# A change to a kernel

A Trainium2 kernel in raw Bass. Each change is traced through the code before it is run; then its result is given, and at the end why.

## The inputs

From the reference program:

~~~python
D_MODEL = 1024
BATCH = 1
SEQ = 1024
DEPTH = 1
DEC_BATCH = 8
DEC_SEQ = 8
PAST_LEN = 4096
PAGE_SIZE = 128
HEAD_DIM = 64
A_HEADS = 6
A_WIDTH = A_HEADS * HEAD_DIM
A_DECAY_LORA = 64
A_ICLR_LORA = 64
A_GATE_LORA = 128
A_GN_EPS = 64e-5
A_COLS = 3 * A_WIDTH + A_DECAY_LORA + A_ICLR_LORA + A_GATE_LORA
SB_HEADS = 4
SB_WIDTH = SB_HEADS * HEAD_DIM
SB_COLS = 3 * SB_WIDTH
SB_BIAS_INIT = -8.0
DIL_GROUPS = ((128, 1), (512, 4), (2048, 16))
DIL_HEADS_PER_GROUP = 2
DIL_HEADS = DIL_HEADS_PER_GROUP * len(DIL_GROUPS)
DIL_WIDTH = DIL_HEADS * HEAD_DIM
DIL_OUT_WIDTH = DIL_HEADS_PER_GROUP * HEAD_DIM
DIL_COLS = 3 * DIL_WIDTH
ALIBI_MAX_EXP = 8.0
N_BRANCHES = 3
GATE_COLS = N_BRANCHES * D_MODEL
IN_COLS = A_COLS + SB_COLS + DIL_COLS + GATE_COLS
D_FF = ((8 * D_MODEL // 3 + 127) // 128) * 128
CONV_WIDTH = 3
Q_BLOCK = 128
NORM_EPS = 1e-6
kernel_name = "hybrid_rwkv7_stickbreak_dilated_decoder_step"
~~~

The reference program's inputs, by name, type and shape:

~~~text
x_prompt: float32 [1, 1024, 1024]
x_sample: float32 [8, 8, 1024]
cache_sb_k: float32 [1, 320, 128, 4, 64]
cache_sb_v: float32 [1, 320, 128, 4, 64]
page_table: int32 [8, 32]
cache_win0: float32 [1, 8, 128, 2, 2, 64]
cache_win1: float32 [1, 8, 512, 2, 2, 64]
cache_win2: float32 [1, 8, 2048, 2, 2, 64]
state_wkv: float32 [1, 8, 6, 64, 64]
state_shift: float32 [1, 8, 1024]
state_conv: float32 [1, 8, 2, 5632]
norm_mix: float32 [1, 1024]
w_in: float32 [1, 1024, 6400]
rwkv_mu: float32 [1, 1408]
rwkv_w0: float32 [1, 384]
rwkv_w2: float32 [1, 64, 384]
rwkv_a0: float32 [1, 384]
rwkv_a2: float32 [1, 64, 384]
rwkv_g2: float32 [1, 128, 384]
rwkv_k_k: float32 [1, 384]
rwkv_k_a: float32 [1, 384]
rwkv_r_k: float32 [1, 6, 64]
rwkv_ln_w: float32 [1, 384]
rwkv_ln_b: float32 [1, 384]
sb_bias: float32 [1, 4]
w_branch_a: float32 [1, 384, 1024]
w_branch_b: float32 [1, 256, 1024]
w_branch_c: float32 [1, 128, 1024]
w_out: float32 [1, 1024, 1024]
norm_ffn: float32 [1, 1024]
w_up: float32 [1, 1024, 5632]
conv_w: float32 [1, 3, 5632]
conv_b: float32 [1, 5632]
w_down: float32 [1, 2816, 1024]
norm_final: float32 [1024]
~~~

## The kernel

This version passes the check below. Parts that the changes do not touch are left out, as marked.

~~~python
from contextlib import ExitStack, contextmanager
import numpy as np
import concourse.bass as bass
from concourse import mybir
ALU = mybir.AluOpType
ACT = mybir.ActivationFunctionType
AX = mybir.AxisListType
F32, F32R, I32 = mybir.dt.float32, mybir.dt.float32r, mybir.dt.int32
P = 128
D = 1024
KT = D // P
SEQ, NB, NQ = 1024, 8, 8
TS = NB * NQ
T = SEQ + TS
TP = T + NB
HD = 64
AH, AW = 6, 384
AT = 11
GATE_TILE, IN_TILES = 26, 50
PAIRS = 3
# ... lines 21 to 29 left out
CHUNK = 64
NU = SEQ // CHUNK + 1
LEVELS = 6
CH = ((0, 384), (384, 352), (736, 352))
# ... lines 34 to 97 left out
def high(eng, dst, src):
    return eng.tensor_copy(dst.bitcast(F32R), src)
def low(eng, dst, x, xh):
    return eng.tensor_tensor(dst.bitcast(F32R), x, xh, ALU.subtract)
def product(nc, out, w, x, start, stop):
    (wh, wl), (xh, xl) = ((t.bitcast(F32R) for t in pair) for pair in (w, x))
    nc.tensor.matmul(out, wh, xl, start=start, stop=False)
    nc.tensor.matmul(out, wh, xh, start=False, stop=False)
    return nc.tensor.matmul(out, wl, xh, start=False, stop=stop)
# ... lines 107 to 109 left out
def semaphores(g, made=()):
    made = list(made)
    def sem(name):
        made.append(g.nc.alloc_semaphore(name))
        return made[-1]
    g.sem = sem
    yield
    g.nc.clear_and_free_semaphores(made)
    g.nc.all_engine_barrier()
def build(nc, a, outs, scratch):
    with ExitStack() as ctx:
        g = Tensors()
        g.nc, g.a, g.o, g.dr = nc, a, outs, scratch
        sb = lambda name, shape, dt=F32: ctx.enter_context(nc.sbuf_tensor(name, shape, dt))
        g.ps = ctx.enter_context(nc.psum_tensor("ps", [P, 8, 512], F32))
# ... lines 125 to 130 left out
        g.inv = sb("inv", [P, TP])
        c0 = PROWS["conv_b"][0]
        g.cb = g.par[:, c0:c0 + UT]
        g.col = lambda name, i: g.par[:, PROWS[name][0] + i:PROWS[name][0] + i + 1]
        tensor = lambda name, shape: nc.sbuf_tensor(name, shape, F32)
        g.pj = nc.dram_tensor("scr_pj", (IN_TILES - AT, P, T), F32, kind="Internal").ap()
        with tensor("o", [P, 6, T]) as g.branches:
            g.oa, g.ob, g.oc = g.branches[:, 0:3, :], g.branches[:, 3:5, :], g.branches[:, 5, :]
            with tensor("aux", [P, 3, P]) as g.aux:
                g.blk, g.tri, g.untri = (g.aux[:, i, :] for i in range(3))
                with tensor("pa", [P, AT, T]) as g.pa:
                    flat = g.pa[:, :, :].rearrange("p k t -> p (k t)")
                    g.qb, g.qc = g.pa[:, 0:6, :], g.pa[:, 0:9, :]
                    g.kvt = flat[:, 6 * T:6 * T + 9 * 512].rearrange("p (j n) -> p j n", n=512)
                    g.over = flat[:, 6 * T + 9 * 512:]
# ... lines 146 to 151 stand in the diff
                        g.bonus = nc.dram_tensor("scr_bn", (PAIRS, P, T), F32, kind="Internal").ap()
                        with semaphores(g), tensor("xl_a", [P, KT, TP]) as g.xl, tensor("xh_a", [P, KT, TP]) as g.xh:
                            g.s_xs = [g.sem(f"s_xs{i}") for i in range(5)]
                            g.s_ls = g.sem("s_ls")
                            stage_load(g)
                            a_project(g)
                        with semaphores(g):
                            with ExitStack() as inner:
                                delta(g, inner)
                            a_finish(g)
                    with semaphores(g):
# ... lines 163 to 174 stand in the diff
    NJ = NT + 1
    RX, RG = len(g.s_xs), 2
    tokens = lambda j: P if j < NT else TS
    with ExitStack() as ctx:
        sb = lambda name, shape, dt=F32: ctx.enter_context(nc.sbuf_tensor(f"ld_{name}", shape, dt))
        prow = sb("prow", [NPROW, P])
        cwrow = sb("cwrow", [UT, 3, P])
        crow = g.avt[0:2 * NB, :, :].rearrange("p k t -> p (k t)")[:, 0:2 * FF]
# ... lines 183 to 188 left out
        room = g.pa[:, :, :].rearrange("p k t -> p (k t)")
        xrow = room[:, 0:NJ * D].rearrange("p (i d) -> p i d", d=D)
        shrow = room[0:NB, NJ * D:(NJ + 1) * D]
        last = g.branches[0:NB + 1, 5, 0:D]
        xt = g.branches[:, 0:5, :].rearrange("p a t -> p (a t)")[:, 0:RX * D].rearrange("p (i k n) -> p i k n", i=RX, n=P)
        names = ("row", "par", "xt", "xc", "xg", "h", "l", "pt", "pc", "z", "ss", "mean", "root", "inv", "bt", "bc", "nl", "lt",
# ... lines 195 to 198 left out
        with nc.Block() as block:
            @block.sync
            def _(eng):
                def load(dst, src, sem, count):
                    eng.dma_start(dst, src).then_inc(s[sem], 16)
# ... lines 204 to 216 left out
                for j in range(NJ):
                    n = tokens(j)
                    eng.wait_ge(s["xc"], 2 * (j + 1))
                    eng.dma_start(g.dr["xt"][:, :, j * P:j * P + n], xt[:, j % RX, :, 0:n]).then_inc(g.s_xs[j % RX], 16)
                eng.wait_ge(s["lc"], 2)
                eng.dma_start(g.o["shift_prompt"][0], last[0:1, :]).then_inc(g.s_ls, 16)
                eng.dma_start(g.o["shift_sample"][0], last[1:1 + NB, :]).then_inc(g.s_ls, 16)
            @block.tensor
            def _(eng):
                eng.wait_ge(s["row"], 16 * rows[0])
                nc.tensor.transpose(g.ps[:, 4, 0:NPROW], prow[:, :], g.ident[0:NPROW, 0:NPROW]).then_inc(s["pt"], 1)
                for j in range(NJ):
                    n = tokens(j)
                    eng.wait_ge(s_x[j], 16)
                    for h in range(2):
# ... lines 232 to 239 left out
                        mm.then_inc(s["xt"], 1)
# ... lines 241 to 267 left out
            def _(eng):
# ... lines 269 to 272 left out
                for j in range(NJ):
# ... lines 274 to 276 left out
                    for h in range(2):
                        u = 2 * j + h
                        eng.wait_ge(s["xt"], u + 1)
                        if j >= RX:
                            eng.wait_ge(g.s_xs[j % RX], 16)
# ... lines 282 to 284 left out
                    nc.scalar.copy(g.xh[:, :, j * P:j * P + n].bitcast(F32R), xg[:, j % RG, :, 0:n]).then_inc(s["h"], 1)
# ... lines 286 to 291 left out
            def _(eng):
                eng.memset(ss[:, :], 1.0).then_inc(s["z"], 1)
                eng.memset(g.inv[:, T:TP], 1.0).then_inc(s["z"], 1)
                for j in range(NJ):
                    n = tokens(j)
                    eng.wait_ge(s["h"], j + 1)
                    low(eng, g.xl[:, :, j * P:j * P + n], xg[:, j % RG, :, 0:n], g.xh[:, :, j * P:j * P + n]).then_inc(s["l"], 1)
                eng.wait_ge(s["ph"], 1)
                low(eng, g.xl[:, :, T:TP], prev[:, :, :], g.xh[:, :, T:TP]).then_inc(s["l"], 1)
            @block.vector
            def _(eng):
# ... lines 303 to 306 left out
                for j in range(NJ):
# ... lines 308 to 312 left out
                    for h in range(2):
                        u = 2 * j + h
                        eng.wait_ge(s["xt"], u + 1)
# ... lines 316 to 328 left out
                high(eng, g.xh[:, :, T:TP], prev[:, :, :]).then_inc(s["ph"], 1)
# ... lines 330 to 344 left out
def a_project(g):
    nc, a, pa, V_ = g.nc, g.a, g.pa, g.nc.vector
    w = a["w_in"][0].rearrange("(k p) f -> p k f", p=P)
    R, K, V, LWA = 0, 3, 6, 9
    NJ = SEQ // P + 1
# ... lines 350 to 353 left out
    with ExitStack() as ctx:
        sb = lambda name, shape, dt=F32: ctx.enter_context(nc.sbuf_tensor(name, shape, dt))
        wt = sb("ap_wt", [P, KT, P])
        wl, wh = sb("ap_wl", [P, 2, KT, P]), sb("ap_wh", [P, 2, KT, P])
# ... lines 358 to 377 left out
        with nc.Block() as block:
            @block.sync
            def _(eng):
                for t in range(IN_TILES):
                    if t:
                        eng.wait_ge(s["ws"], t)
                    eng.dma_start(wt[:, :, :], w[:, :, t * P:(t + 1) * P]).then_inc(s["w"], 16)
# ... lines 385 to 391 left out
            def _(eng):
                for t in range(IN_TILES):
                    eng.wait_ge(s["wh"], t + 1)
                    low(eng, wl[:, t % 2], wt[:, :, :], wh[:, t % 2]).then_inc(s["ws"], 1)
            @block.tensor
            def _(eng):
# ... lines 398 to 402 left out
                def bonus(p, c, b):
# ... lines 404 to 454 left out
                for t in range(IN_TILES):
                    b = t % 2
                    eng.wait_ge(s["ws"], t + 1)
# ... lines 458 to 466 left out
            def _(eng):
                def sigmoid(p, half, c, b):
                    c0, n = TILES[c]
                    dst, par = ((ld, "rwkv_w0"), (g.av[:, p, :], "rwkv_a0"))[half]
                    eng.wait_ge(s["lo"], 6 * p + 3 * half + c + 1)
                    nc.scalar.activation(dst[:, c0:c0 + n], g.ps[:, 6 + b, 0:n], ACT.Sigmoid, bias=g.col(par, p)).then_inc(s["lx"], 1)
                def prepare(p, k):
# ... lines 474 to 481 left out
                    elif k == 2:
# ... lines 483 to 487 left out
                        nc.scalar.activation(e0, pa[:, K + p, :], ACT.Square, scale=g.col("rwkv_k_k", p)).then_inc(s["kk"], 1)
# ... lines 489 to 504 left out
                    elif k == 7:
                        eng.wait_ge(s["took"], 6 * p + 3)
                        eng.dma_start(g.bonus[p], bn).then_inc(s["bn"], 16)
                        eng.wait_ge(s["r0"], p + 1)
                        nc.scalar.activation(e0, ld, ACT.Exp, scale=RATE).then_inc(s["ex"], 1)
                for t in range(AT, IN_TILES):
# ... lines 511 to 514 left out
                    eng.dma_start(g.pj[t - AT], row(t)).then_inc(s_st[t % 2], 16)
                    if t == AT:
                        eng.wait_ge(s["mix"], AT)
                        nc.scalar.activation(pa[0:HD, LWA, :], pa[0:HD, LWA, :], ACT.Tanh).then_inc(s["th"], 1)
# ... lines 519 to 524 left out
            def _(eng):
# ... lines 526 to 532 left out
                for i, sem in enumerate(g.s_xs):
                    eng.wait_ge(sem, 16 * len(range(i, SEQ // P + 1, len(g.s_xs))))
                eng.wait_ge(g.s_ls, 32)
                def weights(t):
                    if t < IN_TILES:
                        eng.wait_ge(s["w"], 16 * (t + 1))
                        if t >= 2:
                            eng.wait_ge(s["mm"], t - 1)
                        high(eng, wh[:, t % 2], wt[:, :, :]).then_inc(s["wh"], 1)
# ... lines 542 to 551 left out
                def bonus(p, c, b):
                    c0, n = TILES[c]
                    eng.wait_ge(s["bs"], 3 * p + c + 1)
                    V_.tensor_tensor(bn[:, c0:c0 + n], g.ps[:, 6 + b, 0:n], pa[:, V + p, c0:c0 + n], ALU.mult).then_inc(s["took"], 1)
# ... lines 556 to 559 left out
                def prepare(p, k):
# ... lines 561 to 580 left out
                    elif k == 4:
# ... lines 582 to 584 left out
                        V_.scalar_tensor_tensor(out=g.at[:, p, :], in0=pa[:, R + p, :], scalar=g.col("rwkv_r_k", p),
                                                in1=pa[:, K + p, :], op0=ALU.mult, op1=ALU.mult).then_inc(s["rk"], 1)
# ... lines 587 to 593 left out
                    elif k == 6:
# ... lines 595 to 597 left out
                        V_.tensor_tensor(pa[:, R + p, :], pa[:, R + p, :], e0, ALU.mult).then_inc(s["r0"], 1)
# ... lines 599 to 611 left out
                for t in range(IN_TILES):
                    weights(t + 1)
                    eng.wait_ge(s["mm"], t + 1)
                    if t >= 2:
                        eng.wait_ge(s["mix"], min(t - 1, AT))
# ... lines 617 to 624 left out
                    if t == AT:
                        k0 = PROWS["rwkv_k_a"][0]
                        V_.tensor_scalar(omk[:, :], g.par[:, k0:k0 + PAIRS], -1.0, 1.0, ALU.mult, ALU.add).then_inc(s["om"], 1)
                        link(V_.memset(nrm[TS:P, :, NJ - 1, :], 1.0))
                    prepare(*step(t))
                    if t == LAST:
                        link(V_.tensor_tensor(end[:, :, :], end[:, :, :], mid[:, :, :], ALU.subtract))
                        V_.tensor_tensor(end[:, 0:NU - 2, :], end[:, 0:NU - 2, :], mid[:, 1:NU - 1, :], ALU.add).then_inc(s["end"], 1)
# ... lines 633 to 649 left out
def delta(g, ctx):
    nc, a, pa, V_ = g.nc, g.a, g.pa, g.nc.vector
    sb = lambda name, shape, dt=F32: ctx.enter_context(nc.sbuf_tensor(f"dp_{name}", shape, dt))
# ... lines 653 to 670 left out
    of = lambda p: slice(p * TS, (p + 1) * TS)
# ... lines 672 to 682 left out
    R, K, V, A, B = pa[:, R0:R0 + 3], pa[:, K0:K0 + 3], pa[:, V0:V0 + 3], g.at, g.av
# ... lines 684 to 688 left out
    with nc.Block() as block:
# ... lines 690 to 734 left out
        def _(eng):
# ... lines 736 to 887 left out
            def part(bk, lhs, rhs, sem):
# ... lines 889 to 1074 left out
def a_finish(g):
    nc, a, oa, V_ = g.nc, g.a, g.oa, g.nc.vector
    NJ = SEQ // P + 1
# ... lines 1078 to 1080 left out
        sb = lambda name, shape, dt=F32: ctx.enter_context(nc.sbuf_tensor(name, shape, dt))
# ... lines 1082 to 1196 left out
def stage_branch_b(g):
    nc = g.nc
    with ExitStack() as ctx:
        g.pk = ctx.enter_context(nc.sbuf_tensor("bs_pk", [P, 2, NB // 2, 4, 256], F32))
        g.pv0 = ctx.enter_context(nc.sbuf_tensor("bs_pv0", [P, 1, NB // 2, 4, 256], F32))
        g.pt = ctx.enter_context(nc.sbuf_tensor("bs_pt", [1, NB * NPAGE], I32))
        g.hide = ctx.enter_context(nc.sbuf_tensor("bs_hide", [P, 2, TS], I32))
        g.hot = ctx.enter_context(nc.sbuf_tensor("bs_hot", [P, SBH], F32))
        g.s_pt, g.s_bc, g.s_pv0 = g.sem("bs_pt"), g.sem("bs_c"), g.sem("bs_pv0")
        g.s_pk = [[g.sem(f"bs_pk{n}{i}") for i in range(NB // 2)] for n in range(2)]
        b_prompt(g)
        b_sample(g)
def b_prompt(g):
    nc, a, V_ = g.nc, g.a, g.nc.vector
    NT = SEQ // P
    with ExitStack() as ctx:
        sb = lambda name, shape, dt=F32: ctx.enter_context(nc.sbuf_tensor(f"bq_{name}", shape, dt))
# ... lines 1214 to 1217 left out
        at = sb("at", [P, NA, 2, 512])
# ... lines 1219 to 1226 left out
        top = lambda i: units[i][2] == 4 * units[i][1] + 3
# ... lines 1228 to 1233 left out
        with nc.Block() as block:
# ... lines 1235 to 1322 left out
            def _(eng):
                high(eng, tri[:, 0, :], g.tri).then_inc(s["t"], 1)
                high(eng, tri[:, 1, :], g.untri).then_inc(s["t"], 1)
                for i in range(NUN):
# ... lines 1327 to 1330 left out
                    high(eng, sph[:, i % NS, :, c0:512], sp[:, i % NL, :, c0:512]).then_inc(s["sh"], 1)
                    eng.wait_ge(s["sh"], i + 1)
                    low(eng, spl[:, i % NS, :, c0:512], sp[:, i % NL, :, c0:512], sph[:, i % NS, :, c0:512]).then_inc(s["sl"], 1)
            @block.scalar
            def _(eng):
                nc.scalar.preload_act_table_set("natural_log_exp_and_others")
                for j in range(0, NT + 1, 2):
                    n = P if j < NT else TS
                    eng.wait_ge(s["kt"], j + 1)
                    nc.scalar.copy(g.kvt[0:n, j, :], g.ps[0:n, O0, :]).then_inc(s["ka"], 1)
# ... lines 1341 to 1358 left out
            def _(eng):
                V_.memset(zero[:, :], 0.0).then_inc(s["c"], 1)
                for j in range(1, NT + 1, 2):
                    eng.wait_ge(s["kt"], j + 1)
                    V_.tensor_copy(g.kvt[:, j, :], g.ps[:, O0 + 1, :]).then_inc(s["kv"], 1)
# ... lines 1364 to 1406 left out
def b_sample(g):
    nc, a, V_ = g.nc, g.a, g.nc.vector
# ... lines 1409 to 1413 left out
    with ExitStack() as ctx:
        sb = lambda name, shape, dt=F32: ctx.enter_context(nc.sbuf_tensor(f"bs_{name}", shape, dt))
# ... lines 1416 to 1455 left out
        with nc.Block() as block:
# ... lines 1457 to 1586 left out
            def _(eng):
                eng.wait_ge(s["init"], 2)
                for p in range(2):
                    for e in range(2):
                        rows, h = slice(HD * e, HD * e + HD), 2 * p + e
                        V_.tensor_copy(qz[rows, p, :, NQ * h:NQ * h + NQ],
                                       g.qb[rows, p, SEQ:T].rearrange("r (b q) -> r b q", q=NQ)).then_inc(s["q"], 1)
# ... lines 1594 to 1683 left out
def stage_branch_c(g):
    nc = g.nc
    with ExitStack() as ctx:
        g.new = g.over_c[0:TS, 0:6 * P].rearrange("t (a g n) -> t a g n", a=2, g=3)
        g.s_w = [g.sem(f"cs_w{b}") for b in range(NB)]
        g.win0 = ctx.enter_context(nc.sbuf_tensor("cs_win0", [P, NB // 2, 13, 2 * P], F32))
        g.win1 = ctx.enter_context(nc.sbuf_tensor("cs_win1", [P, NB // 2, 13, 2 * P], F32))
        c_prompt(g)
        c_sample(g)
# ... lines 1693 to 1698 left out
def c_prompt(g):
    nc, a, V_, qc = g.nc, g.a, g.nc.vector, g.qc
    NT = SEQ // P
    with ExitStack() as ctx:
        sb = lambda name, shape, dt=F32: ctx.enter_context(nc.sbuf_tensor(name, shape, dt))
        jbias = sb("cq_jbias", [P, 2, 2, 384])
        bias = g.over_c[:, 6 * P:6 * P + 512].rearrange("p (e n) -> p e n", n=256)
        sc = sb("cq_sc", [P, 2, 2, 384])
# ... lines 1707 to 1731 left out
        def queries(i, x):
            kind, m = units[i]
            return (0, m) if kind == F else (1 + x // 2, ("eighth", m))
        def keys(i, x):
            kind, m = units[i]
# ... lines 1737 to 1742 left out
        with nc.Block() as block:
            @block.sync
            def _(eng):
# ... lines 1746 to 1750 left out
                def store(dst, src):
                    eng.dma_start(dst, src).then_inc(s["st"], 16)
# ... lines 1753 to 1783 left out
            def _(eng):
                def scores(i):
                    if i >= 2:
                        eng.wait_ge(s["sc"], i - 1)
                    kind, m = units[i]
                    for x in parts(i):
                        gi, kb = keys(i, x)
                        if m == 0:
                            eng.wait_ge(g.s_qc[gi], 16)
                            eng.wait_ge(g.s_qc[3 + gi], 16)
# ... lines 1794 to 1799 left out
                def fill(f):
# ... lines 1801 to 1805 left out
                    for q, (gi, m) in enumerate(tiles):
                        eng.wait_ge(g.s_qc[(3 + 3 * n if what == "new" else 6 if what == "v" else 3) + gi], 16)
# ... lines 1808 to 1833 left out
                def final(h):
                    eng.wait_ge(s["fin"], h + 1)
                    eng.wait_ge(s["sc"], NUN - 1)
# ... lines 1837 to 1852 left out
            def _(eng):
                def filled(f):
# ... lines 1855 to 1859 left out
                    else:
                        dst = vt if what == "v" else kt
# ... lines 1862 to 1869 left out
                def weights(h):
                    eng.wait_ge(s["df"], h + 1)
                    nc.scalar.activation(st[:, h, 1:3], st[:, h, 1:3], ACT.Exp).then_inc(s["e2"], 1)
# ... lines 1873 to 1875 left out
                for i in range(NUN + 2):
# ... lines 1877 to 1880 left out
                    if i < NUN:
                        kind, m = units[i]
                        eng.wait_ge(s["nm"], i + 1)
                        for e in range(2):
                            nc.scalar.activation(sc[:, i % 2, e, skip(i):width(i)], sc[:, i % 2, e, skip(i):width(i)], ACT.Exp,
                                                 bias=res[:, kind, m, P + 2 + e:P + 3 + e],
                                                 accum_out=res[:, kind, m, P + e:P + e + 1]).then_inc(s["ex"], 1)
# ... lines 1888 to 1894 left out
            def _(eng):
# ... lines 1896 to 1921 left out
                for i in range(NUN + 2):
                    if i < NUN:
                        kind, m = units[i]
# ... lines 1925 to 1928 left out
                        if m == 0:
                            eng.wait_ge(s["c" if kind == J else "cb"], 16)
                        shift = bias[:, :, c0:c1] if kind == F else jbias[:, m // 4]
                        V_.scalar_tensor_tensor(out=sc[:, k, :, c0:c1], in0=g.ps[:, 2 * k:2 * k + 2, c0:c1], scalar=HD ** -0.5,
                                                in1=shift, op0=ALU.mult, op1=ALU.add).then_inc(s["sc"], 1)
                        eng.wait_ge(s["sc"], i + 1)
                        V_.tensor_reduce(mx[:, :], sc[:, k, :, c0:c1], AX.X, ALU.max).then_inc(s["mx"], 1)
                        eng.wait_ge(s["mx"], i + 1)
                        V_.tensor_scalar(res[:, kind, m, neg], mx[:, :], -1.0, None, ALU.mult).then_inc(s["nm"], 1)
                        eng.wait_ge(s["nm"], i + 1)
                    if i >= 2:
                        kind, m = units[i - 2]
                        eng.wait_ge(s["o"], i - 1)
                        V_.tensor_copy(res[:, kind, m, values], g.ps[:, 6 + i % 2, 0:P]).then_inc(s["oe"], 1)
# ... lines 1943 to 1954 left out
def c_sample(g):
    nc, a, V_, qc = g.nc, g.a, g.nc.vector, g.qc
    STEP = (1, 4, 8)
    CLS = [(gi, r) for gi in range(3) for r in range(STEP[gi])]
    OF = (slice(0, 1), slice(1, 5), slice(5, 13))
    NC = len(CLS)
    S0 = 192
    with ExitStack() as ctx:
        sb = lambda name, shape, dt=F32: ctx.enter_context(nc.sbuf_tensor(f"cs_{name}", shape, dt))
# ... lines 1964 to 1966 left out
        over = g.over_c[:, 6 * P:]
        qf = over[:, 0:384].rearrange("p (g b e q) -> p g b e q", g=3, b=NB, e=2)
        kT = sb("kT", [P, 4, 4, P])
        hot = over[:, 384:592].rearrange("p (c n) -> p c n", n=16)
        bias = over[:, 592:592 + 3 * S0].rearrange("p (g n) -> p g n", n=S0)
        flat = kT[:, :, :, :].rearrange("p x c n -> p (x c n)")
        sc = flat[:, 0:3 * S0].rearrange("p (g n) -> p g n", n=S0)
        st = sb("st", [P, 4])
        pn = flat[0:TS, 3 * S0:3 * S0 + 3 * P].rearrange("p (g n) -> p g n", n=P)
        o = flat[:, 1024:1024 + P]
# ... lines 1977 to 1979 left out
        names = ("c", "h", "z", "q", "tp", "ta", "tv", "s", "sn", "sc", "mx", "nm", "ex", "iv", "t", "pm", "pn", "o", "ot", "of")
        s = {n: g.sem(f"cs_{n}") for n in names}
        with nc.Block() as block:
            @block.sync
            def _(eng):
# ... lines 1985 to 1990 stand in the diff
                eng.memset(qf[:, :, :, :, :], 0.0).then_inc(s["z"], 1)
            @block.tensor
            def _(eng):
                def turn(gr, x):
# ... lines 1995 to 2040 left out
                nc.tensor.transpose(g.ps[:, 6, 0:P], o[:, :], g.ident).then_inc(s["of"], 1)
            @block.scalar
            def _(eng):
# ... lines 2044 to 2053 left out
                nc.scalar.activation(sc[:, :, :], sc[:, :, :], ACT.Exp, bias=st[:, 1:2]).then_inc(s["ex"], 1)
            @block.vector
            def _(eng):
# ... lines 2057 to 2081 left out
                V_.scalar_tensor_tensor(out=sc[:, :, :], in0=g.ps[:, 0:3, 0:S0], scalar=HD ** -0.5, in1=bias[:, :, :],
                                        op0=ALU.mult, op1=ALU.add).then_inc(s["sc"], 1)
                eng.wait_ge(s["sc"], 1)
                V_.tensor_reduce(st[:, 0:1], sc[:, :, :], AX.XY, ALU.max).then_inc(s["mx"], 1)
# ... lines 2086 to 2097 left out
                V_.tensor_reduce(st[:, 2:3], sc[:, :, :], AX.XY, ALU.add).then_inc(s["iv"], 1)
# ... lines 2099 to 2103 left out
                eng.wait_ge(s["of"], 1)
                for e in range(2):
                    rows = slice(HD * e, HD * e + HD)
                    V_.tensor_copy(g.oc[rows, SEQ:T].rearrange("p (b q) -> p b q", q=NQ),
                                   g.ps[rows, 6, 0:P].rearrange("p (b e q) -> p b e q", e=2, q=NQ)[:, :, e, :])
# ... lines 2109 to 2127 stand in the diff
        with nc.Block() as block:
            @block.sync
            def _(eng):
                for n, (f, i) in enumerate(units):
                    if n >= NG:
                        eng.wait_ge(s["m"], n - NG + 1)
# ... lines 2134 to 2182 stand in the diff
                    eng.wait_ge(s["b"], n + 1)
                    eng.wait_ge(s_g[n % NG], 16 * (n // NG + 1))
                    if i == 0 and f >= 2:
                        eng.wait_ge(s["ml"], f - 1)
# ... lines 2187 to 2201 stand in the diff
    w_up = a["w_up"][0].rearrange("(k p) f -> p k f", p=P)
    w_down = a["w_down"][0].rearrange("(k p) f -> p k f", p=P)
    S0, E = 2 + SEQ, EXT - 2
    samp = lambda t, o: t[:, S0:EXT].rearrange("p (b q) -> p b q", q=NQ + 2)[:, :, o:o + NQ]
    column = lambda t, half, j: t[:, half * FT + j:half * FT + j + 1]
    columns = ((lambda t, k: t[:, k, 0:SEQ], lambda r: r[:, 0:SEQ]),
               (lambda t, k: t[:, k, SEQ:T].rearrange("p (b q) -> p b q", q=NQ), lambda r: samp(r, 0)))
    free = g.branches[:, :, :].rearrange("p a t -> p (a t)")
# ... lines 2210 to 2222 left out
    NJ = SEQ // P + 1
# ... lines 2224 to 2226 left out
    cols = (slice(0, 768), slice(768, T))
    blocks = (range(0, 6), range(6, NJ))
    chunks = lambda n: GROUPS[units[n][3]] if units[n][:2] == ("down", L) else CH
    with ExitStack() as ctx:
        sb = lambda name, shape, dt=F32: ctx.enter_context(nc.sbuf_tensor(f"fu_{name}", shape, dt))
        ah, al = sb("ah", [P, PART, T]), sb("al", [P, PART, T])
        wt, wl, wh, READY = g.wt, g.wl, g.wh, 2
# ... lines 2234 to 2237 left out
        acc = {"sq": u[:, 1, 2:2 + T], "fq": inv}
        whole = slice(0, T)
        gain, last = cv[:, 0, 0:D], cv[0:TS, 1, 0:D]
        rows = lambda j: x1[:, :, j * P:(j + 1) * P] if j < NJ - 1 else last.rearrange("p (k n) -> p k n", n=P)
        names = ("z", "mm", "ev", "wh", "ws", "sync", "pool", "vec", "sq", "ac", "xh", "xl", "sm", "mean", "root", "inv",
# ... lines 2243 to 2248 stand in the diff
                  "down": lambda i, t, h: w_down[:, parts[i][0]:parts[i][0] + parts[i][1], t * P:(t + 1) * P]}
        def ups(eng, body):
            for j in range(FT):
                body(next(i for i, (j0, nj) in enumerate(parts) if j0 <= j < j0 + nj), j)
        with nc.Block() as block:
            @block.sync
            def _(eng):
                for n, (kind, i, t, h) in enumerate(units):
                    if n < READY:
                        continue
                    if n > READY:
                        eng.wait_ge(s["ws"], n - READY)
                    eng.dma_start(wt[:, 0:width(n)], source[kind](i, t, h)).then_inc(s["w"], 16)
                for j in range(NJ):
                    eng.wait_ge(s["ya"] if j % 2 == 0 else s["yv"], j // 2 + 1)
                    dst = g.o["y_prompt"][0, j * P:(j + 1) * P, :] if j < NJ - 1 else g.o["y_sample"].rearrange("b q d -> (b q) d")
                    eng.dma_start(dst.rearrange("t (k n) -> t k n", n=P), rows(j)).then_inc(s["out"], 16)
# ... lines 2266 to 2269 left out
            def _(eng):
                def weights(n):
                    if n < NUM:
                        eng.wait_ge(s["wh"], n - READY + 1)
                        low(eng, wl[:, n % 2, 0:width(n)], wt[:, 0:width(n)], wh[:, n % 2, 0:width(n)]).then_inc(s["ws"], 1)
                def add(t, sem, at, before, base):
                    eng.wait_ge(s[sem], before + t + 1)
                    if t:
                        eng.wait_ge(s["ac"], base + t)
                        eng.tensor_tensor(acc[sem][:, at], acc[sem][:, at], sq[sem](t)[:, at], ALU.add).then_inc(s["ac"], 1)
                    else:
                        eng.tensor_copy(acc[sem][:, at], sq[sem](t)[:, at]).then_inc(s["ac"], 1)
                eng.memset(u[:, :, 0:2], 0.0).then_inc(s["z"], 1)
                eng.memset(tok[:, :], 1.0).then_inc(s["z"], 1)
                for n, (kind, i, t, h) in enumerate(units):
# ... lines 2285 to 2287 left out
                    elif kind == "up":
# ... lines 2289 to 2299 left out
                        weights(n + 2)
                        if h:
                            eng.wait_ge(s["ah"], j + 1)
                            for there, here in columns:
                                ins = low(eng, there(al, j - parts[i][0]), here(act), there(ah, j - parts[i][0]))
                            ins.then_inc(s["al"], 1)
                    else:
                        weights(n + 2)
# ... lines 2308 to 2310 left out
            def _(eng):
                def dense(n, c, c0, m, ks, xh, xl, first, last):
                    for k in ks:
                        mm = product(nc, g.ps[:, 3 * (n % 2) + c, 0:m], (wh[:, n % 2, k, :], wl[:, n % 2, k, :]),
                                     (xh[:, k, c0:c0 + m], xl[:, k, c0:c0 + m]), first and k == ks[0], last and k == ks[-1])
                    return mm
                def ready(n):
                    if n >= READY:
                        eng.wait_ge(s["ws"], n - READY + 1)
                        eng.wait_ge(s["ev"], n - 1)
# ... lines 2321 to 2327 stand in the diff
                    mm.then_inc(s["mm"], 1)
                def down(n, ks, first, last):
                    for k in ks:
                        eng.wait_ge(s["al"], parts[units[n][1]][0] + k + 1)
# ... lines 2332 to 2335 left out
                def sums():
                    eng.wait_ge(s["ac"], KT)
                    for q, (c0, m) in enumerate(((0, 512), (512, 512), (1024, TS))):
                        if q == 2:
                            eng.wait_ge(s["mean"], 1)
                        nc.tensor.matmul(g.ps[:, 6 + q % 2, 0:m], g.ones, acc["sq"][:, c0:c0 + m], start=True, stop=True).then_inc(s["sm"], 1)
# ... lines 2342 to 2349 left out
                def turn_first(t, q):
                    eng.wait_ge(s["ev"], number["down", L, t, 0] + 1)
                    eng.wait_ge(s["te"], 2 * t + q)
                    for j in blocks[0][4 * q:4 * q + 4]:
                        mm = nc.tensor.transpose(g.ps[:, 6, (j % 4) * P:(j % 4) * P + P], x1[:, t, j * P:(j + 1) * P], g.ident)
# ... lines 2355 to 2405 left out
                            squares(0, True)
                turn_second(KT - 2)
                squares(1, False)
                turn_second(KT - 1)
# ... lines 2410 to 2415 stand in the diff
                        eng.wait_ge(s["ac"], base + t - 1)
                    nc.scalar.activation(sq[sem](t)[:, at], x1[:, t, at], ACT.Square).then_inc(s[sem], 1)
                def split(c):
                    c0, m = CH[c]
                    for k in range(KT):
                        nc.scalar.activation(mh[:, k, c0:c0 + m].bitcast(F32R), x1[:, k, c0:c0 + m], ACT.Copy,
                                             scale=g.col("norm_ffn", k)).then_inc(s["xh"], 1)
                def conv_rows(f):
# ... lines 2424 to 2430 left out
                    at = slice(f * 4 * P, (f + 1) * 4 * P)
                    eng.dma_start(g.o["conv_prompt"][0, 0][:, at], crow(f)[0:2, :]).then_inc(s_c[f % 2], 16)
                    eng.dma_start(g.o["conv_sample"][0].rearrange("b r f -> (b r) f")[:, at], crow(f)[2:CR, :]).then_inc(s_c[f % 2], 16)
                def roots(h):
                    eng.wait_ge(s["fm"], h + 1)
                    at = slice(blocks[h][0], blocks[h][-1] + 1)
# ... lines 2437 to 2479 left out
            def _(eng):
                def weights(n):
                    if n < NUM:
                        eng.wait_ge(s["w"], 16 * (n - READY + 1))
                        eng.wait_ge(s["mm"], n - 1)
                        high(eng, wh[:, n % 2, 0:width(n)], wt[:, 0:width(n)]).then_inc(s["wh"], 1)
# ... lines 2486 to 2490 left out
                def split(c):
                    c0, m = CH[c]
                    for k in range(KT):
                        eng.wait_ge(s["xh"], KT * c + k + 1)
                        V_.scalar_tensor_tensor(out=ml[:, k, c0:c0 + m].bitcast(F32R), in0=x1[:, k, c0:c0 + m],
                                                scalar=g.col("norm_ffn", k), in1=mh[:, k, c0:c0 + m], op0=ALU.mult,
                                                op1=ALU.subtract).then_inc(s["xl"], 1)
# ... lines 2498 to 2504 left out
                def turned(t, h):
                    eng.wait_ge(s["fq"], KT * h + t + 1)
                    eng.wait_ge(s["gn"], 16)
                    part = gain[:, t * P:(t + 1) * P]
                    def put(c0, nj, src):
                        V_.tensor_tensor(x1[:, t, c0:c0 + nj * P].rearrange("p (j n) -> p j n", n=P),
                                         src.rearrange("p (j n) -> p j n", n=P),
                                         part.rearrange("p (a n) -> p a n", a=1).broadcast_to([P, nj, P]), ALU.mult).then_inc(s["te"], 1)
# ... lines 2513 to 2539 left out
                def up(n, i, j, h):
# ... lines 2541 to 2545 left out
                    for c, (c0, m) in enumerate(CH):
# ... lines 2547 to 2550 left out
                    weights(n + 2)
# ... lines 2552 to 2564 left out
                        eng.wait_ge(s["sg"], j + 1)
                        V_.tensor_tensor(cv[:, 0, 0:E], sg, cv[:, 0, 0:E], ALU.mult).then_inc(s["m"], 1)
                        eng.wait_ge(s["m"], j + 1)
                        eng.wait_ge(s["cv"], 2 * j + 2)
                        V_.tensor_tensor(act[:, 0:E], cv[:, 0, 0:E], act[:, 0:E], ALU.mult).then_inc(s["act"], 1)
# ... lines 2570 to 2575 stand in the diff
                            for c in range(3):
                                split(c)
                    elif kind == "up":
                        if n == KT:
                            factor()
                        up(n, i, t, h)
                    else:
                        add(n, t)
                        weights(n + 2)
# ... lines 2585 to 2596 left out
_INS = ['x_prompt', 'x_sample', 'cache_sb_k', 'cache_sb_v', 'page_table', 'cache_win0', 'cache_win1', 'cache_win2',
        'state_wkv', 'state_shift', 'state_conv', 'norm_mix', 'w_in', 'rwkv_mu', 'rwkv_w0', 'rwkv_w2', 'rwkv_a0',
        'rwkv_a2', 'rwkv_g2', 'rwkv_k_k', 'rwkv_k_a', 'rwkv_r_k', 'rwkv_ln_w', 'rwkv_ln_b', 'sb_bias', 'w_branch_a',
        'w_branch_b', 'w_branch_c', 'w_out', 'norm_ffn', 'w_up', 'conv_w', 'conv_b', 'w_down', 'norm_final']
# ... lines 2601 to 2609 left out
def declare(nc, inputs):
# ... lines 2611 to 2619 left out
    scratch = {"xt": nc.dram_tensor("scr_xt", (P, KT, T), F32, kind="Internal").ap(),
               "xh": nc.dram_tensor("scr_xh", (P, KT, T), F32, kind="Internal").ap(),
               "xl": nc.dram_tensor("scr_xl", (P, KT, T), F32, kind="Internal").ap()}
# ... lines 2623 to 2631 left out
~~~

## The check

Each version is built for the chip and then run in the instruction-level simulator with its race detector on. The run must end, and the outputs must be finite and agree with the reference within bounds. A version can fail by a data race, a semaphore race, a deadlock, NaN or inf, wrong values, a read of memory that it has not written, or a refusal by the build. The simulator fills memory that was never written with NaN and refuses most reads of bytes that still belong to an earlier tile. The race detector takes semaphore waits and drains, with what follows from them, as order. Queue order serves between TensorE's matmuls and transposes, except in the row-tile case below; on another engine it does not order a compute instruction's write after an earlier compute instruction's read, whatever the distance. It also counts as data races, when nothing orders them, two engines on one PSUM bank and 32-partition quadrant, reads included; two matmuls from different row tiles of one tiling mode into one bank and quadrant; and two Pool instructions in which different Q7 cores both read or both write the same 16 partitions, the cores being counted from each operand's start partition. A wait on an engine's compute instruction covers its earlier compute instructions. Most reads of SBUF or PSUM bytes last written under another tensor's name are refused, padding included.

## Change 1, to the kernel above

~~~diff
--- before.py
+++ after.py
@@ -146,6 +146,9 @@
                     g.over_c = flat[:, 9 * T:]
                     kept = [nc.alloc_semaphore(f"kept{n}") for n in range(15)]
                     g.s_qb, g.s_qc = kept[0:6], kept[6:15]
+                    g.wb = g.pa[:, 0:6, 0:KT * P].rearrange("p o (f n) -> p o f n", n=P)
+                    g.acc, g.part, g.wt = g.pa[:, 6:8, :], g.pa[:, 8, :], flat[:, 9 * T:9 * T + KT * P].rearrange("p (k n) -> p k n", n=P)
+                    g.s_wb = [nc.alloc_semaphore(f"kept_wb{o}") for o in range(6)]
                     with tensor("avt", [P, 2 * PAIRS, T]) as g.avt, \
                             tensor("sc", [P, NU - 1, PAIRS]) as g.sc, tensor("scs", [P, PAIRS, NB]) as g.scs:
                         g.av, g.at = g.avt[:, 0:PAIRS, :], g.avt[:, PAIRS:2 * PAIRS, :]
@@ -163,12 +166,13 @@
                         stage_branch_b(g)
                     with semaphores(g, kept):
                         stage_branch_c(g)
-            with tensor("mh", [P, KT, T]) as mh, tensor("ml", [P, KT, T]) as ml, tensor("x1", [P, KT, T]) as x1, \
-                    tensor("fu_wt", [P, KT, P]) as g.wt, tensor("fu_wl", [P, 2, KT, P]) as g.wl, tensor("fu_wh", [P, 2, KT, P]) as g.wh:
-                with semaphores(g):
-                    stage_merge(g, mh, ml, x1)
-                with semaphores(g):
-                    stage_out_ffn(g, mh, ml, x1)
+                    with tensor("mh", [P, KT, T]) as mh, tensor("ml", [P, KT, T]) as ml, \
+                            tensor("fu_wl", [P, 2, KT, P]) as g.wl, tensor("fu_wh", [P, 2, KT, P]) as g.wh:
+                        x1 = g.pa[:, 0:KT, :]
+                        with semaphores(g, g.s_wb):
+                            stage_merge(g, mh, ml, x1)
+                        with semaphores(g):
+                            stage_out_ffn(g, mh, ml, x1)
 def stage_load(g):
     nc, a, V_ = g.nc, g.a, g.nc.vector
     NT = SEQ // P
@@ -1985,6 +1989,9 @@
                 eng.dma_start(hot[:, :, :], a["c_cls"]).then_inc(s["h"], 16)
                 load_windows(g, eng, g.win1, g.s_w, (NB - 3, NB - 1))
                 eng.dma_start(bias[:, :, :], a["c_sbias"]).then_inc(s["c"], 16)
+                for o, (x, k) in enumerate((x, k) for i, x in enumerate("abc") for k in range(3 - i)):
+                    eng.dma_start(g.wb[:, o].rearrange("p f n -> p (f n)"),
+                                  a[f"w_branch_{x}"][0, k * P:(k + 1) * P, :]).then_inc(g.s_wb[o], 16)
             @block.gpsimd
             def _(eng):
                 eng.memset(qm[:, :, :, :], 0.0).then_inc(s["z"], 1)
@@ -2109,19 +2116,16 @@
 EXT = 2 + SEQ + NB * (NQ + 2)
 PART = 6
 CR = 2 + 2 * NB
+HEAD = 3
 def stage_merge(g, mh, ml, x1):
     nc, a, V_ = g.nc, g.a, g.nc.vector
-    wbr = [a[f"w_branch_{x}"][0].rearrange("(k p) (f n) -> p k f n", p=P, n=P) for x in "abc"]
+    w_out = a["w_out"][0].rearrange("(k p) f -> p k f", p=P)
+    wb, acc, part = g.wb, g.acc, g.part
     NG = 4
     with ExitStack() as ctx:
         sb = lambda name, shape, dt=F32: ctx.enter_context(nc.sbuf_tensor(name, shape, dt))
-        wb = sb("wb", [P, 2, 6, P])
         gate = sb("mg_gate", [P, NG, T])
-        acc = sb("mg_acc", [P, 2, T])
-        part = sb("mg_part", [P, T])
-        s = {n: g.sem(f"mg_{n}") for n in ("b", "m", "add", "mh", "ml", "x1", "w", "wh", "ws")}
-        s_b = [g.sem(f"mg_b{i}") for i in range(2)]
-        w_out = a["w_out"][0].rearrange("(k p) f -> p k f", p=P)
+        s = {n: g.sem(f"mg_{n}") for n in ("b", "m", "add", "mh", "ml", "w", "wh", "ws", "x1")}
         s_g = [g.sem(f"mg_g{i}") for i in range(NG)]
         first_tile = (0, 3, 5)
         units = [(f, i) for f in range(KT) for i in range(3)]
@@ -2134,49 +2138,45 @@
                     eng.dma_start(gate[:, n % NG, :], g.pj[GATE_TILE - AT + KT * i + f]).then_inc(s_g[n % NG], 16)
                     if n == 5:
                         eng.dma_start(g.wt[:, :, :], w_out[:, :, 0:P]).then_inc(s["w"], 16)
-                    if 2 * KT - 2 <= n < 3 * KT - 2:
-                        t = n - (2 * KT - 2)
-                        eng.dma_start(x1[:, t, :], g.dr["xt"][:, t, :]).then_inc(s["x1"], 16)
-                    if n == 11:
+                    if n == 14:
                         eng.wait_ge(s["ws"], 1)
                         eng.dma_start(g.wt[:, :, :], w_out[:, :, P:2 * P]).then_inc(s["w"], 16)
-                eng.wait_ge(s["x1"], 16 * KT)
+                eng.wait_ge(s["b"], 3 * KT - 2)
+                eng.dma_start(x1[:, 0:HEAD, :], g.dr["xt"][:, 0:HEAD, :]).then_inc(s["x1"], 16)
+                eng.wait_ge(s["x1"], 16)
             @block.gpsimd
             def _(eng):
                 for f in range(KT):
                     eng.wait_ge(s["mh"], f + 1)
                     low(eng, ml[:, f, :], acc[:, f % 2, :], mh[:, f, :]).then_inc(s["ml"], 1)
-                    if f in (2, 4):
-                        eng.wait_ge(s["wh"], f // 2)
-                        low(eng, g.wl[:, f // 2 - 1], g.wt[:, :, :], g.wh[:, f // 2 - 1]).then_inc(s["ws"], 1)
+                    if f in (2, 5):
+                        eng.wait_ge(s["wh"], 1 + f // 5)
+                        low(eng, g.wl[:, f // 5], g.wt[:, :, :], g.wh[:, f // 5]).then_inc(s["ws"], 1)
             @block.tensor
             def _(eng):
                 for n, (f, i) in enumerate(units):
                     if n >= 2:
                         eng.wait_ge(s["m"], n - 1)
-                    if i == 0:
-                        eng.wait_ge(s_b[f % 2], 48 * (f // 2 + 1))
                     for c, (c0, m) in enumerate(CH):
                         for k in range(3 - i):
                             o = first_tile[i] + k
-                            mm = nc.tensor.matmul(g.ps[:, 3 * (n % 2) + c, 0:m], wb[:, f % 2, o, :], g.branches[:, o, c0:c0 + m],
+                            if f == 0 and c == 0:
+                                eng.wait_ge(g.s_wb[o], 16)
+                            mm = nc.tensor.matmul(g.ps[:, 3 * (n % 2) + c, 0:m], wb[:, o, f, :], g.branches[:, o, c0:c0 + m],
                                                   start=(k == 0), stop=(k == 2 - i))
                     mm.then_inc(s["b"], 1)
+                eng.wait_ge(s["m"], 3 * KT - 1)
+                eng.wait_ge(s["ws"], 1)
+                for c, (c0, m) in enumerate(CH):
+                    for k in range(KT - 1):
+                        eng.wait_ge(s["ml"], k + 1)
+                        product(nc, g.ps[:, c, 0:m], (g.wh[:, 0, k, :], g.wl[:, 0, k, :]),
+                                (mh[:, k, c0:c0 + m], ml[:, k, c0:c0 + m]), k == 0, False)
             @block.scalar
             def _(eng):
-                def weights(f):
-                    if f >= 2:
-                        eng.wait_ge(s["b"], 3 * (f - 1))
-                    for i in range(3):
-                        at = slice(first_tile[i], first_tile[i] + 3 - i)
-                        eng.dma_start(wb[:, f % 2, at, :], wbr[i][:, :, f, :]).then_inc(s_b[f % 2], 16)
-                weights(0)
-                weights(1)
                 for f in range(KT):
                     eng.wait_ge(s["add"], 2 * f + 2)
                     nc.scalar.copy(mh[:, f, :].bitcast(F32R), acc[:, f % 2, :]).then_inc(s["mh"], 1)
-                    if f + 2 < KT:
-                        weights(f + 2)
             @block.vector
             def _(eng):
                 for n, (f, i) in enumerate(units):
@@ -2187,15 +2187,15 @@
                     if i == 2 or i == 1 and f:
                         eng.wait_ge(s["add"], 2 * f + i - 1)
                     for c, (c0, m) in enumerate(CH):
-                        dst = (acc[:, f % 2] if i == 0 else part)[:, c0:c0 + m]
+                        dst = (acc[:, f % 2, :] if i == 0 else part)[:, c0:c0 + m]
                         ins = V_.tensor_tensor(dst, gate[:, n % NG, c0:c0 + m], g.ps[:, 3 * (n % 2) + c, 0:m], ALU.mult)
                     ins.then_inc(s["m"], 1)
                     if i:
                         eng.wait_ge(s["m"], n + 1)
-                        V_.tensor_tensor(acc[:, f % 2, :], acc[:, f % 2, :], part[:, :], ALU.add).then_inc(s["add"], 1)
-                    if i == 2 and f in (1, 3):
-                        eng.wait_ge(s["w"], 16 * (f // 2 + 1))
-                        high(eng, g.wh[:, f // 2], g.wt[:, :, :]).then_inc(s["wh"], 1)
+                        V_.tensor_tensor(acc[:, f % 2, :], acc[:, f % 2, :], part, ALU.add).then_inc(s["add"], 1)
+                    if i == 2 and f in (1, 4):
+                        eng.wait_ge(s["w"], 16 * (1 + f // 4))
+                        high(eng, g.wh[:, f // 4], g.wt[:, :, :]).then_inc(s["wh"], 1)
 def stage_out_ffn(g, mh, ml, x1):
     nc, a, V_ = g.nc, g.a, g.nc.vector
     w_out = a["w_out"][0].rearrange("(k p) f -> p k f", p=P)
@@ -2243,6 +2243,8 @@
                  "st", "t0", "t1", "cv", "sg", "m", "act", "ah", "al", "co", "ct", "cc", "co2",
                  "w", "gn", "tr", "te", "fq", "fa", "fs", "fm", "fr", "fi", "ya", "yv", "out")
         s = {n: g.sem(f"fu_{n}") for n in names}
+        KEPT = ((HEAD, 5), (5, KT))
+        s_i = [g.sem(f"fu_i{i}") for i in range(len(KEPT))]
         s_c = [g.sem(f"fu_c{i}") for i in range(2)]
         source = {"out": lambda i, t, h: w_out[:, :, t * P:(t + 1) * P],
                   "up": lambda i, j, h: w_up[:, :, h * FF + j * P:h * FF + (j + 1) * P],
@@ -2321,7 +2323,7 @@
                 def full(n):
                     ready(n)
                     for c, (c0, m) in enumerate(CH):
-                        for k in range(KT):
+                        for k in range(KT) if n else (KT - 1,):
                             if n == KT:
                                 eng.wait_ge(s["xl"], KT * c + k + 1)
                             mm = dense(n, c, c0, m, [k], mh, ml, k == 0, k == KT - 1)
@@ -2410,6 +2412,9 @@
                 squares(1, True)
             @block.scalar
             def _(eng):
+                for i, (k0, k1) in enumerate(KEPT):
+                    eng.wait_ge(s["w"], 16 * (i + 1))
+                    eng.dma_start(x1[:, k0:k1, :], g.dr["xt"][:, k0:k1, :]).then_inc(s_i[i], 16)
                 def square(t, n, sem, at, base):
                     eng.wait_ge(s["ev"], n + 1)
                     if t >= 2:
@@ -2570,6 +2575,8 @@
                 eng.wait_ge(s["z"], 2)
                 for n, (kind, i, t, h) in enumerate(units):
                     if kind == "out":
+                        if t >= HEAD:
+                            eng.wait_ge(s_i[next(i for i, (k0, k1) in enumerate(KEPT) if k0 <= t < k1)], 16)
                         add(n, t)
                         weights(n + 2)
                         if t == KT - 1:
~~~

### Trace

1. The diff, hunk by hunk.
 - build: `g.wb` = `g.pa[:, 0:6, 0:1024]`, `g.acc` = pa rows 6:8, `g.part` = pa row 8, `g.wt` = flat from 9T for 1024 words, and six semaphores `kept_wb{o}`.
 - build tail: merge and ffn move inside `pa`; `x1 = g.pa[:, 0:8, :]`; `mh`, `ml`, `fu_wl`, `fu_wh` are tensors.
 - c_sample sync: six weight loads into `g.wb`.
 - stage_merge: loads of `wb`, x1 and wt move; tensor adds a partial product of out tile 0 (k 0..6) into banks 0 to 2.
 - stage_out_ffn: `full(0)` does only k = 7; x1 rows 3:8 are loaded by scalar on `s_i`; vector waits on `s_i`.

2. Space. Before, the tail held branches 6T, aux (closed before mh), mh, ml, x1 at 8T each, wt 4 KiB, wl and wh 8 KiB each. T = 1088, so one row is 4352 B. Now aux (1536 B) and pa (11 rows, 47872 B) stay, and x1 (34816 B) and fu_wt (4096 B) go. Growth for the ffn is 47872 + 1536 − 34816 − 4096 = 10496 B. The fixed part: branches 26112, aux 1536, pa 47872, mh + ml 69632, wl + wh 16384, in all 161536 B. `inv` is TP = 1096 words, 4384 B, giving 165920. The ffn adds ah and al, 2·6·4352 = 52224, giving 218144 B. The active partition is 224 KiB = 229376 B, and about 208 KiB (212992) remains if the 16 KiB descriptor scratch is reserved. Does this already exceed?

3. The same sum for the passing code: branches 26112 + inv 4384 + mh/ml/x1 104448 + wt/wl/wh 20480 + ah/al 52224 = 207648 B, plus `g.par`, `g.ident`, `g.ones` (512 B each for the last two) and, unless they lie in tensors counted already, the ffn's u, cv, act, tok. `u` has at least [2, EXT]: EXT = 2 + 1024 + 80 = 1106 words, 8848 B, reaching 216496, above 212992 unless those lie elsewhere. The printed `free = g.branches[...]` with a flat view shows that u, cv and the like can be carved out of `branches`. cv and u take 4·4424 = 17696 B of 26112 B, so carving fits. So the passing sum is near 207648 + 1024 + par, about 209 KB, or more if the scratch is not reserved.

4. After the change, 218144 + 1024 + par is at least 219168 B. This exceeds 212992 B by over 6 KB if the 16 KiB carveout is taken, but not 229376 B. Which limit binds? The Trainium skill states about 208 KiB usable with the scratch reserved. The author could have shrunk nothing: no hunk removes a tensor in the ffn.

5. Does another phase of the passing kernel decide the limit? In stage_load plus a_project: branches 26112, aux 1536, pa 47872, avt 26112, sc 16·3·4 = 192, scs 96, xl and xh 8·1096·4·2 = 70144, inv 4384: 176448 B. a_project adds wt 4096, wl + wh 16384: 196928 B. Its unprinted `ld`, `bn`, `e0`, `end`, `mid`, `nrm`, `omk` may be more: `bn` and `ld` rows are 4352 each, 205632 B. `nrm` is [P, ?, 9, ?]; `mid` and `end` are about 3·17 words each. With ident, ones and par about 207 KB or above. That neither passes 212992 clearly nor excludes it.
 Branch C: branches, aux, pa, inv = 79904 B; win0 and win1 are 4·13·256·4 = 53248 each, 106496: 186400 B. c_prompt adds jbias 2·2·384·4 = 6144 and sc 6144: 198688 B; kt, vt and `res` are unprinted: `res[:, kind, m, 0:132]` with kinds J and F and m up to 8 is about 2·8·132·4 = 8448 B, giving 207136 B, and kt, vt are at least 2 KiB. That sum approaches 212992 and might pass it. If kt and vt are [P, n, 1024-ish], the total would be over. So the printed lines leave the limit open between the two figures.

6. `ah` and `al` are `[P, PART, T]`, PART = 6, printed and unchanged. `mh` and `ml` are live for the up product, so nothing is overlapped. With par and conv_w: conv_b alone takes UT columns; FF = 2816 (2730 rounded up to 2816), UT = 2·22 = 44, so par and conv_w together hold over 44 + 132 + norms, about 200 to 300 words, near 1 KiB. The total after is near 220.3 KB plus small ffn tensors. The passing one is 10496 B lower, near 209.8 KB, thus 3.1 KB under 212992. `free` is 6528 words, of which cv 2·1106 and u 2·1106 take 4424. The earlier code fits under both limits.

7. c_sample loads. `g.wb` covers rows 0:6, words 0:1024; `g.qc` is rows 0:9. c_prompt reads qc prompt columns 0:1024, and its Block has closed before c_sample's. c_sample uses qc only at SEQ:T, by the printed `g.oc[rows, SEQ:T]` pattern; columns 1024:1088 lie outside wb. `over_c` starts at 9T, outside. Does c_sample's work read rows 0:6 below 1024? The reading lines are left out, but sample queries and keys are tokens SEQ:T. `[128, 1024]` source rows match 8·128.

8. Semaphores. `semaphores(g, kept)` frees kept; `semaphores(g, g.s_wb)` copies the list by `list(made)`, frees after merge. g.s_wb[o] gets 16 once; tensor waits 16 per o at f = 0, c = 0: all six are met. The DMAs may fly across the barrier after branch C; their semaphores are not cleared there, so no clear race. They complete before the first read.

9. Merge regions. acc rows 6:8, part row 8 end at 9T; wt 9T:9T+1024 within 11T = 9T + 2176. over_c's c_sample data were read before its block ended. `o`, `kT` are separate. All operands are under "pa", written there.

10. wt timing: load 1 at n = 5; high at f = 1 (`wh` 1); low at f = 2 → ws 1; load 2 at n = 14 after ws ≥ 1; n = 14 needs `m` ≥ 11, f = 3, so ws 1 comes free of it. High at f = 4, i = 2 waits w 32; low at f = 5 waits wh 2. There is no cycle: sync at n = 14 needs only work up to f = 3. Load 2 overwrites wt after low 1, which followed high 1.

11. Tensor partial: `m` ≥ 23 means units 0..22 evacuated; unit 22 uses banks 0 to 2 and unit 23 banks 3 to 5. Good. ml ≥ 7 implies mh ≥ 7. wh[0] is covered by ws 1. wl[0] likewise. start at k = 0 in each bank; no other matmul touches banks 0 to 2 before `full(0)`, which uses banks 0..2 with first = (7 == 0) False and last True. Accumulation persists over blocks.

12. x1 rows 0:3 load after b ≥ 22: unit 21 (f = 7, i = 0) done reads wb 0,1,2; units 22, 23 read rows 3,4 and 5. Correct: first unit 21 is the 22nd. x1 rows 3:5 and 5:8 load in the ffn after merge has ended. Row 5 wb, rows 6,7 acc are free then. Scalar waits w ≥ 16, 32 in ffn: loads for units 2 and 3; unit 3 needs ws ≥ 1, from weights(2) in add of unit 0, where t = 0 < HEAD needs no `s_i`. Progress holds. Unit 4's load could only raise w higher.

13. Rows for t = 3, 4 wait s_i[0], for 5..7 s_i[1]; `ev` square waits come after scalar's DMAs. Scalar blocks at w ≥ 32 needing gpsimd's ws 1, which needs wh 1, needing `mm` ≥ 1 on vector: no scalar part. The ffn's wt reuse at word 9T does not meet x1, ending at 8T.

14. Weighing. Order, semaphores and accumulation close; the riskiest new access, x1 over the branch weights, is closed by `eng.wait_ge(s["b"], 3 * KT - 2)`. The remaining risk is space: 10496 B more on an ffn that comes near 220 KB. Step 5 shows other phases already near 207 KB with kt, vt and more unseen, so the binding limit is not settled by the printed lines. The skill's "about 208 KiB usable" belongs to the software ring carveout, which this kernel's sync and scalar queues need not have. The deliberate sizing leans to a fit, and the forecast is a pass with the space refusal as the main alternative.

Verdict before the run: it passes the check (chance of passing: 66 in 100).

### Result

The version was refused by the build.

~~~text
AssertionError: ran out of SBUF while allocating tensor fu_al (dt.float32[128, 6, 1088]); need 26112B, have 15968B (base=213376, top=229344)
  line 2636, in kernel: build(nc, *tensors)
  line 175, in build: stage_out_ffn(g, mh, ml, x1)
  line 2232, in stage_out_ffn: ah, al = sb("ah", [P, PART, T]), sb("al", [P, PART, T])
  line 2231, in <lambda>: sb = lambda name, shape, dt=F32: ctx.enter_context(nc.sbuf_tensor(f"fu_{name}", shape, dt))
~~~

## Trying a fix

`fu_al` needs 26112 B above base 213376, but only 15968 B remain: 10144 B short. Step 2 counted the growth, 10496 B, but steps 4 and 14 left the limit open. Moving the tail inside `pa` set it off: `aux` (1536 B) and `pa` (47872 B) stay open, while only `x1` (34816 B) and `fu_wt` (4096 B) go. Rows 8 to 10 of `pa` hold 13056 B, yet the FFN uses 4096 B there. Without the growth 352 B would remain; left-out lines after `fu_al` likely need some, so a repair should recover all 10496 B. Closing `aux` gives 1536 B; three rows of `al` in `pa`, less a separate `fu_wt`, give 8960 B. Moving `fu_wl` there and closing `aux` would give only 9728 B.

~~~diff
--- before.py
+++ after.py
@@ -137,7 +137,7 @@
         with tensor("o", [P, 6, T]) as g.branches:
             g.oa, g.ob, g.oc = g.branches[:, 0:3, :], g.branches[:, 3:5, :], g.branches[:, 5, :]
-            with tensor("aux", [P, 3, P]) as g.aux:
-                g.blk, g.tri, g.untri = (g.aux[:, i, :] for i in range(3))
-                with tensor("pa", [P, AT, T]) as g.pa:
+            with tensor("pa", [P, AT, T]) as g.pa:
+                with tensor("aux", [P, 3, P]) as g.aux:
+                    g.blk, g.tri, g.untri = (g.aux[:, i, :] for i in range(3))
                     flat = g.pa[:, :, :].rearrange("p k t -> p (k t)")
                     g.qb, g.qc = g.pa[:, 0:6, :], g.pa[:, 0:9, :]
@@ -148,5 +148,5 @@
                     g.s_qb, g.s_qc = kept[0:6], kept[6:15]
                     g.wb = g.pa[:, 0:6, 0:KT * P].rearrange("p o (f n) -> p o f n", n=P)
-                    g.acc, g.part, g.wt = g.pa[:, 6:8, :], g.pa[:, 8, :], flat[:, 9 * T:9 * T + KT * P].rearrange("p (k n) -> p k n", n=P)
+                    g.acc, g.part = g.pa[:, 6:8, :], g.pa[:, 8, :]
                     g.s_wb = [nc.alloc_semaphore(f"kept_wb{o}") for o in range(6)]
                     with tensor("avt", [P, 2 * PAIRS, T]) as g.avt, \
@@ -167,11 +167,11 @@
                     with semaphores(g, kept):
                         stage_branch_c(g)
-                    with tensor("mh", [P, KT, T]) as mh, tensor("ml", [P, KT, T]) as ml, \
-                            tensor("fu_wl", [P, 2, KT, P]) as g.wl, tensor("fu_wh", [P, 2, KT, P]) as g.wh:
-                        x1 = g.pa[:, 0:KT, :]
-                        with semaphores(g, g.s_wb):
-                            stage_merge(g, mh, ml, x1)
-                        with semaphores(g):
-                            stage_out_ffn(g, mh, ml, x1)
+                with tensor("mh", [P, KT, T]) as mh, tensor("ml", [P, KT, T]) as ml, tensor("fu_wt", [P, KT, P]) as g.wt, \
+                        tensor("fu_wl", [P, 2, KT, P]) as g.wl, tensor("fu_wh", [P, 2, KT, P]) as g.wh:
+                    x1 = g.pa[:, 0:KT, :]
+                    with semaphores(g, g.s_wb):
+                        stage_merge(g, mh, ml, x1)
+                    with semaphores(g):
+                        stage_out_ffn(g, mh, ml, x1)
 def stage_load(g):
     nc, a, V_ = g.nc, g.a, g.nc.vector
@@ -2205,6 +2205,7 @@
     samp = lambda t, o: t[:, S0:EXT].rearrange("p (b q) -> p b q", q=NQ + 2)[:, :, o:o + NQ]
     column = lambda t, half, j: t[:, half * FT + j:half * FT + j + 1]
-    columns = ((lambda t, k: t[:, k, 0:SEQ], lambda r: r[:, 0:SEQ]),
-               (lambda t, k: t[:, k, SEQ:T].rearrange("p (b q) -> p b q", q=NQ), lambda r: samp(r, 0)))
+    split_row = lambda t, k: t[k // 3][:, k % 3, :] if isinstance(t, tuple) else t[:, k, :]
+    columns = ((lambda t, k: split_row(t, k)[:, 0:SEQ], lambda r: r[:, 0:SEQ]),
+               (lambda t, k: split_row(t, k)[:, SEQ:T].rearrange("p (b q) -> p b q", q=NQ), lambda r: samp(r, 0)))
     free = g.branches[:, :, :].rearrange("p a t -> p (a t)")
     work = free[:, 0:4 * EXT].rearrange("p (a e) -> p a e", e=EXT)
@@ -2230,5 +2231,5 @@
     with ExitStack() as ctx:
         sb = lambda name, shape, dt=F32: ctx.enter_context(nc.sbuf_tensor(f"fu_{name}", shape, dt))
-        ah, al = sb("ah", [P, PART, T]), sb("al", [P, PART, T])
+        ah, al = sb("ah", [P, PART, T]), (g.pa[:, KT:AT, :], sb("al", [P, 3, T]))
         wt, wl, wh, READY = g.wt, g.wl, g.wh, 2
         crow = lambda f: rest[0:CR, f % 2 * 4 * P:(f % 2 + 1) * 4 * P]
@@ -2315,5 +2316,5 @@
                     for k in ks:
                         mm = product(nc, g.ps[:, 3 * (n % 2) + c, 0:m], (wh[:, n % 2, k, :], wl[:, n % 2, k, :]),
-                                     (xh[:, k, c0:c0 + m], xl[:, k, c0:c0 + m]), first and k == ks[0], last and k == ks[-1])
+                                     (xh[:, k, c0:c0 + m], split_row(xl, k)[:, c0:c0 + m]), first and k == ks[0], last and k == ks[-1])
                     return mm
                 def ready(n):
~~~

The recovered 1536 + 13056 − 4096 = 10496 B bring the FFN back to the size of the passing kernel. `part` is dead after the merge, `x1` ends at row 8, and `fu_wt` leaves `pa`. `al` becomes two blocks of three rows, and both printed ways of reaching it, `columns` and `dense`, pick the block through `split_row`. The main risk is a left-out line that indexes `al` directly; a fault hidden behind the refused allocation is the other. A pass is likelier. Chance of passing: 66 in 100.

The patched version was refused by the build.

~~~text
DOES NOT COMPILE: [INTERNAL_ERROR] [NCC_INLA001] Unhandled exception with message: === BIR verification failed ===
Reason: Instruction output is consumed by FP32r matmult I-21818 but is not rounded to FP32r
Instruction: I-65
Opcode: DMACopy
Instruction Source: (DMACopy: I-65)Source Kernel "kernel:"File "kernel.py",line 207
Output index: 0
Argument AP:
Access Pattern: [[11968,8],[1,1024]]
Offset: 9216
Memory Location: {pa}@SB<0,51840>(128x47872)#Internal DebugInfo: <pa||[128, 11, 1088]>
[cut]
~~~

### A second try, on top of the first

The space fault is gone: the build now gets through allocation to the verifier, but the first patch fell short. It put three rows of `al` into `pa` at words 8704 to 11968, and `dense` passes them to `product`, which bitcasts `xl` to F32R. By the verifier's rule the write it names, whose output it counts as consumed by an FP32r matmul, has to be rounded. The DMA `I-65`, line 207, writes 8 partitions from word 9216 of `pa` for 1024 words, which matches `shrow`, as float32, and these words overlap `al`. The later writes by `low` do not satisfy that rule. Every row of `pa` takes such writes, so moving within `pa` cannot help. For those three rows the one product that reads `xl` has to be a float32 matmul; the others stay F32R. The message is cut after the location.

~~~diff
--- before.py
+++ after.py
@@ -100,7 +100,8 @@
 def low(eng, dst, x, xh):
     return eng.tensor_tensor(dst.bitcast(F32R), x, xh, ALU.subtract)
-def product(nc, out, w, x, start, stop):
+def product(nc, out, w, x, start, stop, plain=False):
     (wh, wl), (xh, xl) = ((t.bitcast(F32R) for t in pair) for pair in (w, x))
-    nc.tensor.matmul(out, wh, xl, start=start, stop=False)
+    first = (w[0], x[1]) if plain else (wh, xl)
+    nc.tensor.matmul(out, first[0], first[1], start=start, stop=False)
     nc.tensor.matmul(out, wh, xh, start=False, stop=False)
     return nc.tensor.matmul(out, wl, xh, start=False, stop=stop)
@@ -2316,5 +2317,6 @@
                     for k in ks:
                         mm = product(nc, g.ps[:, 3 * (n % 2) + c, 0:m], (wh[:, n % 2, k, :], wl[:, n % 2, k, :]),
-                                     (xh[:, k, c0:c0 + m], split_row(xl, k)[:, c0:c0 + m]), first and k == ks[0], last and k == ks[-1])
+                                     (xh[:, k, c0:c0 + m], split_row(xl, k)[:, c0:c0 + m]), first and k == ks[0], last and k == ks[-1],
+                                     isinstance(xl, tuple) and k < 3)
                     return mm
                 def ready(n):
~~~

No FP32r matmul reaches `al` rows in `pa` any more; the merge already runs float32 matmuls on `wb` in `pa`. The operands are the same bytes, so the sums keep their meaning, and they accumulate in the same group with unchanged flags. The other three rows lie in `fu_al`, which `low` alone writes, rounded. No space or semaphore changes. What remains is a verifier rule on mixed reads of `wh`, or a fault in the run that the refusals hid. Chance of passing: 73 in 100.

The patched version passed the check.

The build and simulation pass, so space and rounding are settled for the check; the patched version was not run on a chip. The patch cures the fault and keeps the early weight loads, the partial product and `x1` in `pa`. It gives up F32R in one of three products for three rows of `al`, and `wt` in `pa`. Reaching `al` only through `columns` and `dense` rested on left-out lines; the build bears it out.

## Why change 1 failed

The rule that decides the case is that all tensors live at once must fit below `top`; it comes from the message. Before the change, closing `pa` and `aux` ahead of the tail protected the line that allocates `fu_al`.

The Trainium skill's SBUF page gives about 208 KiB usable after a 16 KiB scratch. The message's `top` is 32 B below 224 KiB, so the reserve likely sits inside `base`.

A second rule showed only after the first patch; as the message puts it, an instruction output that is consumed by an FP32r matmul is refused if it is not rounded to FP32r. That refusal came from placing `al` in `pa`, not from the change.

On a chip. The build refuses this version, so no program exists and nothing reaches a chip.

The trace in hindsight. Step 14 went wrong. Step 2 had the right growth and 218144 B of tensors. Step 4 saw the total exceed 212992 B "if the 16 KiB carveout is taken". Step 14 then set the reserve aside because it "belongs to the software ring carveout, which this kernel's sync and scalar queues need not have". No printed line turns the scratch off, and the skill's size table subtracts it without condition. Against that limit the tensors of step 2 alone are 5152 B over, before `par` and `ident`.

Step 5 called the limit open because other phases come near 207 KB. Near is not over: none of its sums passed 212992 B, so they gave no evidence for the larger limit. "The deliberate sizing leans to a fit" in step 14 was an assumption, since no FFN tensor had shrunk.

Step 6 put the old kernel about 3.1 KB under the limit; the message's figures leave it 352 B after `fu_al`. Either margin is smaller than the growth. Steps 7 to 13 looked for faults of order, and the patched version, which keeps those loads and waits but moves `wt` out of `pa`, passed with none.

To carry over. When a change keeps a tensor alive into a later stage, sum that stage's live bytes against 224 KiB less the 16 KiB scratch. If the printed tensors alone exceed that, forecast a refusal unless a printed line removes the reserve. Before moving an FP32r operand into such a tensor, check that tensor's writes too: here the build refused an unrounded DMA into words that `low` writes again later.
